# A change to a kernel

A Trainium2 kernel in Tile. Each change is traced through the code before it is run; then its result is given, and at the end why.

## The inputs

From the reference program:

~~~python
D_MODEL = 1024
BATCH = 1
SEQ = 512
DEPTH = 1
MEM_LEN = 256
SSD_HEADS = 16
SSD_HEAD_DIM = 64
SSD_INNER = SSD_HEADS * SSD_HEAD_DIM
SSD_GROUPS = 2
SSD_HEADS_PER_GROUP = SSD_HEADS // SSD_GROUPS
SSD_STATE = 128
SSD_CONV = 4
SSD_CONV_DIM = SSD_INNER + 2 * SSD_GROUPS * SSD_STATE
SSD_CHUNK = 128
RET_HEADS = 8
RET_QK_DIM = 64
RET_V_DIM = 128
RET_QK = RET_HEADS * RET_QK_DIM
RET_INNER = RET_HEADS * RET_V_DIM
RET_CHUNK = 128
ROPE_BASE = 10000.0
MIX_WIDTH = SSD_INNER + RET_INNER
IN_SIZES = (SSD_INNER, SSD_CONV_DIM, SSD_HEADS, RET_QK, RET_QK, RET_INNER, RET_INNER)
IN_COLS = SSD_INNER + SSD_CONV_DIM + SSD_HEADS + 2 * RET_QK + 2 * RET_INNER
XATTN_HEADS = 4
XATTN_HEAD_DIM = D_MODEL // XATTN_HEADS
D_FF = 2752
FFN_CONV = 3
ALPHA = (2.0 * DEPTH) ** 0.25
BETA = (8.0 * DEPTH) ** -0.25
EPS = 1e-5
kernel_name = "hybrid_ssd_retention_deepnorm_layer"
_first_inputs = setup_inputs
_narrow_inputs = setup_inputs
~~~

The reference program's inputs, by name, type and shape:

~~~text
x: float32 [1, 512, 1024]
mem: float32 [1, 256, 1024]
w_in: float32 [1, 1024, 5648]
ssd_conv_w: float32 [1, 4, 1536]
ssd_conv_b: float32 [1, 1536]
ssd_dt_bias: float32 [1, 16]
ssd_a_log: float32 [1, 16]
ssd_d: float32 [1, 16]
ssd_norm_w: float32 [1, 1024]
ret_gn_w: float32 [1, 1024]
ret_gn_b: float32 [1, 1024]
w_mix_out: float32 [1, 2048, 1024]
ln1_g: float32 [1, 1024]
ln1_b: float32 [1, 1024]
w_xq: float32 [1, 1024, 1024]
w_xk: float32 [1, 1024, 1024]
w_xv: float32 [1, 1024, 1024]
w_xo: float32 [1, 1024, 1024]
ln2_g: float32 [1, 1024]
ln2_b: float32 [1, 1024]
w_ffn_up: float32 [1, 1024, 5504]
b_ffn_up: float32 [1, 5504]
ffn_conv_w: float32 [1, 3, 5504]
ffn_conv_b: float32 [1, 5504]
w_ffn_down: float32 [1, 2752, 1024]
ln3_g: float32 [1, 1024]
ln3_b: float32 [1, 1024]
~~~

## The kernel

This version passes the check below. Parts that the changes do not touch are left out, as marked.

~~~python
from contextlib import ExitStack
import concourse.bass as bass
import concourse.tile as tile
from concourse import mybir
from concourse._compat import with_exitstack
F32 = mybir.dt.float32
F32R = mybir.dt.float32r
AF = mybir.ActivationFunctionType
ALU = mybir.AluOpType
AX = mybir.AxisListType
P = 128
T = 512
NT = 4
D = 1024
KD = 8
EPS = 1e-5
ALPHA = 2.0 ** 0.25
NH = 16
RH = 8
# ... lines 20 to 26 stand in the diff
C_KDEC = C_SIN + 128
# ... lines 28 to 34 stand in the diff
def tile_layer(ctx, tc, wst, wdt, xt, xn, memt, rows, small_row, par, cst, mdec, out):
# ... lines 36 to 42 stand in the diff
    mm = ctx.enter_context(tc.tile_pool(name="mm", bufs=4, space=PS))
    ps = ctx.enter_context(tc.tile_pool(name="ps", bufs=4, space=PS))
    uid = [0]
    def nm(s):
        uid[0] += 1
        return f"{s}_{uid[0]}"
    def bank(pool=ps):
        return pool.tile([P, 512], F32, tag="b", name=nm("b"))
    def t2(dt=F32):
        return tmp.tile([P, 512], dt, tag="t2", name=nm("t2"))
# ... lines 53 to 59 stand in the diff
    tt, stt, ts = nc.vector.tensor_tensor, nc.vector.scalar_tensor_tensor, nc.vector.tensor_scalar
    gtt = nc.gpsimd.tensor_tensor
    mmul = nc.tensor.matmul
    def f(t):
        return t.bitcast(F32)
    class Stream:
        def __init__(self):
            self.n = 0
# ... lines 68 to 80 stand in the diff
            while self.n < self.total and self.n <= self.i + LOOK:
                self.push()
            h, l = self.q.pop(0)
            self.i += 1
            return h.rearrange("p (k f) -> p k f", k=n), l.rearrange("p (k f) -> p k f", k=n)
    W = Stream()
    def split_ps(src, h, l):
        nc.scalar.copy(out=h, in_=src)
        tt(out=l, in0=src, in1=f(h), op=sub)
    xT = [slot("x", [P, 4, T], F32R, 4) for _ in range(4)]
# ... lines 91 to 103 stand in the diff
    nc.scalar.dma_start(out=cs, in_=cst)
    ident = cs[:, C_ID:C_ID + P]
# ... lines 106 to 113 stand in the diff
    nc.vector.memset(epst, EPS)
    mhalf = cpool.tile([P, 8], F32, name="mhalf")
    nc.vector.memset(mhalf, -0.5)
    def bcast_row(src):
        r = slot("row", [P, 1024], F32, 2)
        nc.gpsimd.dma_start(out=r, in_=src.partition_broadcast(P))
        return r
    def rsqrt_eps(o, v, n):
        gtt(out=o, in0=v, in1=epst[:, :n], op=add)
        gtt(out=o, in0=o, in1=mhalf[:, :n], op=ALU.pow)
    def mm3(o, a, b, start, stop):
        mmul(o, lhsT=a[0], rhs=b[0], start=start, stop=False)
        mmul(o, lhsT=a[0], rhs=b[1], start=False, stop=False)
        mmul(o, lhsT=a[1], rhs=b[0], start=False, stop=stop)
    def feat_tile(src, n, o=None):
        wh, wl = W.get(8)
        if o is None:
            o = bank(mm)[:, :n]
        for k in range(KD):
            mm3(o, (wh[:, k, :], wl[:, k, :]), src(k), k == 0, k == KD - 1)
        return o
    def tok_half(lhs, nk, nt):
        bs = [bank(mm) for _ in range(nt)]
        for kp in range(0, nk, 2):
            wh, wl = W.get(2)
            for t in range(nt):
                for k in (kp, kp + 1):
                    a = lhs(k, t)
                    if a is None:
                        continue
                    mm3(bs[t], a, (wh[:a[0].shape[0], k - kp, :], wl[:a[0].shape[0], k - kp, :]),
                        k == 0, k == nk - 1 or lhs(k + 1, t) is None)
        return bs
# ... lines 147 to 155 stand in the diff
        w = [pr[:, P_CONV + 5 * i + j:P_CONV + 5 * i + j + 1] for j in range(5)]
        c = t2()
        nc.scalar.activation(out=c, in_=u, func=AF.Identity, bias=w[4], scale=w[3])
        for d in (1, 2, 3):
            stt(out=c[:, d:], in0=u[:, :T - d], scalar=w[3 - d], in1=c[:, d:], op0=mult, op1=add)
        nc.scalar.activation(out=o, in_=c, func=AF.Silu)
    for g in range(2):
        conv_silu(8 + g, BT[:, g, :])
    for g in range(2):
        conv_silu(10 + g, CT[:, g, :])
    for g in range(2):
        b = bank()
        for c in range(NT):
            nc.tensor.transpose(b[:, c * P:(c + 1) * P], BT[:, g, c * P:(c + 1) * P], ident)
        nc.vector.tensor_copy(out=Btm[:, :, g * P:(g + 1) * P], in_=b.rearrange("p (c n) -> p c n", c=NT))
    for half in range(2):
        xs = [t2() for _ in range(4)]
        for j in range(4):
            conv_silu(4 * half + j, xs[j])
        for c in range(NT):
            b = bank()
            for j in range(4):
# ... lines 178 to 247 stand in the diff
        for g in range(2):
            mmul(b[:, g * P:(g + 1) * P], lhsT=BT[:, g, tok], rhs=CT[:, g, tok], start=True, stop=True)
        cbm = t2()
        tt(out=cbm[:, :256].rearrange("p (g l) -> p g l", g=2),
           in0=b[:, :256].rearrange("p (g l) -> p g l", g=2),
           in1=triU.unsqueeze(1).to_broadcast([P, 2, P]), op=mult)
# ... lines 254 to 271 stand in the diff
                h = 4 * q + j
                mmul(yb[:, (h % 8) * 64:(h % 8 + 1) * 64], lhsT=es[:, j * P:(j + 1) * P],
                     rhs=xdt[:, h * 64:(h + 1) * 64], start=True, stop=True)
            if q % 2 == 1:
                tt(out=Xc[:, g * 512:(g + 1) * 512], in0=Xc[:, g * 512:(g + 1) * 512], in1=yb, op=add)
        if c > 0:
            for g in range(2):
                b = bank()
                mmul(b, lhsT=CT[:, g, tok], rhs=H[:, g * 512:(g + 1) * 512], start=True, stop=True)
                o = t2()
                tt(out=hv(o, 8), in0=hv(b, 8), in1=col(ev[:, 0, :], c, 8 * g, 8), op=mult)
                gtt(out=Xc[:, g * 512:(g + 1) * 512], in0=Xc[:, g * 512:(g + 1) * 512], in1=o, op=add)
        if c < NT - 1:
            gtt(out=hv(xdt), in0=hv(xdt), in1=col(ev[:, 1, :], c), op=mult)
            for g in range(2):
                b = bank()
                Hg = H[:, g * 512:(g + 1) * 512]
                mmul(b, lhsT=Btm[:, c, g * P:(g + 1) * P], rhs=xdt[:, g * 512:(g + 1) * 512], start=True, stop=True)
                if c == 0:
                    nc.scalar.copy(out=Hg, in_=b)
# ... lines 292 to 339 stand in the diff
            if scale is None:
# ... lines 341 to 432 stand in the diff
        st = stat(12)
        for n in range(2):
            nc.vector.bn_stats(out=st[:, 6 * n:6 * n + 6], in_=a[:, n * 512:(n + 1) * 512])
        mv = stat(2)
        nc.vector.bn_aggr(out=mv, in_=st.rearrange("p (a b) -> p a b", a=2))
        rs = stat(1)
        rsqrt_eps(rs, mv[:, 1:2], 1)
        stt(out=a, in0=a, scalar=mv[:, 0:1], in1=g_, op0=sub, op1=mult)
        stt(out=a, in0=a, scalar=rs, in1=b_, op0=mult, op1=add)
        if dst is None:
            nc.sync.dma_start(out=out[t * P:(t + 1) * P, :], in_=a)
            return
        for g in range(2):
            b = bank()
            for j in range(4):
                nc.tensor.transpose(b[:, j * P:(j + 1) * P], a[:, (4 * g + j) * P:(4 * g + j + 1) * P], ident)
            split_ps(b.rearrange("p (j t) -> p j t", j=4), dst[g][:, :, t * P:(t + 1) * P],
                     dst[2 + g][:, :, t * P:(t + 1) * P])
    lnrow = {}
    lnrow[0] = (bcast_row(rows[1:2, :]), bcast_row(rows[2:3, :]))
    xT = [slot("x", [P, 4, T], F32R, 4) for _ in range(4)]
    for t in range(NT):
# ... lines 455 to 461 stand in the diff
        nc.scalar.copy(out=h, in_=rv)
        tt(out=l, in0=rv, in1=f(h), op=sub)
        memk.append((h, l))
    def mk(k):
        return memk[k // 4][0][:, k % 4, :], memk[k // 4][1][:, k % 4, :]
    def m_lhs(k, t):
        h, l = mk(k)
        return h[:, t * P:(t + 1) * P], l[:, t * P:(t + 1) * P]
    KM = []
    for h in range(XH):
        b = bank(mm)
        for j in range(2):
            feat_tile(mk, 256, b[:, j * 256:(j + 1) * 256])
# ... lines 475 to 482 stand in the diff
    OT = [None] * 8
    def x_head(h):
# ... lines 485 to 491 stand in the diff
        pm = t2(), t2()
        for tp in range(2):
            b = bank()
            for i in range(2):
                t = 2 * tp + i
                for j in range(2):
                    mm3(b[:, i * 256:(i + 1) * 256],
                        (xq[j][:, 0, t * P:(t + 1) * P], xq[j][:, 1, t * P:(t + 1) * P]),
                        (KM[h][:, 0, j, :], KM[h][:, 1, j, :]), j == 0, j == 1)
            mx, nmx, sums = stat(2), stat(2), stat(2)
            nc.vector.reduce_max(out=mx, in_=b.rearrange("p (i m) -> p i m", i=2), axis=AX.X)
            ts(out=nmx, in0=mx, scalar1=-XSCALE, scalar2=None, op0=mult)
            for i in range(2):
                nc.scalar.activation(out=pm[tp][:, i * 256:(i + 1) * 256], in_=b[:, i * 256:(i + 1) * 256],
                                     func=AF.Exp, bias=nmx[:, i:i + 1], scale=XSCALE, accum_out=sums[:, i:i + 1])
            nc.vector.reciprocal(out=sums, in_=sums)
            for i in range(2):
                ts(out=pm[tp][:, i * 256:(i + 1) * 256], in0=pm[tp][:, i * 256:(i + 1) * 256],
                   scalar1=sums[:, i:i + 1], scalar2=None, op0=mult)
        for m in range(2):
            b = bank()
            for t in range(NT):
                o = (t % 2) * 256 + m * P
                nc.tensor.transpose(b[:, t * P:(t + 1) * P], pm[t // 2][:, o:o + P], ident)
            split_ps(b, pT[2 * m], pT[2 * m + 1])
        for j in range(2):
            d0 = h * 256 + j * P
            b = bank()
            for m in range(2):
                mm3(b, (VM[m][0][:, d0:d0 + P], VM[m][1][:, d0:d0 + P]), (pT[2 * m], pT[2 * m + 1]), m == 0, m == 1)
            o = big([P, 2, T], F32R)
            split_ps(b, o[:, 0, :], o[:, 1, :])
# ... lines 524 to 527 left out
    for n in range(2):
        into_acc(tok_half(tok2(lambda k: OT[k]), 6, NT), n, ALPHA)
    for n in range(2):
        into_acc(tok_half(tok2(lambda k: OT[6 + k]), 2, NT), n)
    xT = [slot("x", [P, 4, T], F32R, 4) for _ in range(4)]
    for t in range(NT):
        norm(1, t, xT)
    lnrow[2] = (bcast_row(rows[5:6, :]), bcast_row(rows[6:7, :]))
    ffp = pr[:, P_FF:P_FF + 5 * NFF].rearrange("p (i j) -> p i j", j=5)
    cw = [cpool.tile([P, NFF], F32, name=f"cw{i}") for i in range(3)]
    tt(out=cw[1], in0=ffp[:, :, 0], in1=ffp[:, :, 4], op=mult)
    tt(out=cw[2], in0=ffp[:, :, 1], in1=ffp[:, :, 4], op=mult)
    tt(out=cw[2], in0=cw[2], in1=cw[1], op=add)
    tt(out=cw[0], in0=ffp[:, :, 2], in1=ffp[:, :, 4], op=mult)
    tt(out=cw[0], in0=cw[0], in1=cw[2], op=add)
    tt(out=cw[0], in0=cw[0], in1=ffp[:, :, 3], op=add)
    fix = cpool.tile([P, NFF, 2], F32, name="fix")
    nc.vector.tensor_copy(out=fix[:, :, 0], in_=cw[2])
    nc.vector.tensor_copy(out=fix[:, :, 1], in_=cw[1])
    def ff_conv(i):
        u = feat_tile(xk, T)
        c = t2()
        nc.scalar.activation(out=c, in_=u, func=AF.Identity, bias=cw[0][:, i:i + 1], scale=ffp[:, i, 2:3])
        for d in (1, 2):
# ... lines 552 to 562 stand in the diff
            cu = ff_conv(2 * j + 1)
            n = P
        else:
            ca = ff_conv(42)
            cu = t2()
            nc.scalar.copy(out=cu[:64, :], in_=ca[64:, :])
            nc.scalar.activation(out=ca[:64, :], in_=ca[:64, :], func=AF.Silu)
            n = 64
        tt(out=ca[:n, :], in0=ca[:n, :], in1=cu[:n, :], op=mult)
        nc.scalar.copy(out=hd[:n, 0, :], in_=ca[:n, :])
        tt(out=hd[:n, 1, :], in0=ca[:n, :], in1=f(hd[:n, 0, :]), op=sub)
        return hd
    first = True
    for j0, j1 in ((0, 8), (8, 16), (16, 22)):
        hid = [hidden(j) for j in range(j0, j1)]
        def lhs(k, t):
# ... lines 579 to 582 left out
        for n in range(2):
            into_acc(tok_half(lhs, j1 - j0, NT), n, ALPHA if first else None)
        first = False
    for t in range(NT):
        norm(2, t, None)
def _feat(w, cols):
    import numpy as np
    w = w[:, cols]
    n = w.shape[1] // P
    return np.ascontiguousarray(w.reshape(KD, P, n, P).transpose(2, 1, 0, 3)).reshape(n, P, 1024)
def _tok(w, rows, cols):
    import numpy as np
    w = w[rows][:, cols]
    k = w.shape[0] // 256
    n = w.shape[1] // 512
    return np.ascontiguousarray(w.reshape(k, 2, P, n, 512).transpose(3, 0, 2, 1, 4)).reshape(n * k, P, 1024)
def _consts():
    import numpy as np
    f32 = np.float32
    i = np.arange(P)
    cst = np.zeros((P, C_W), f32)
    cst[:, C_ID:C_ID + P] = i[:, None] == i[None, :]
    cst[:, C_TRI:C_TRI + P] = i[:, None] <= i[None, :]
    cst[:, C_STR:C_STR + P] = i[:, None] > i[None, :]
    cst[:, C_ONE:C_ONE + P] = 1.0
    freqs = (f32(1.0) / (f32(10000.0) ** np.linspace(0.0, 1.0, 32, dtype=f32))).astype(f32)
    ang = (np.arange(T, dtype=f32)[:, None] * freqs[None, :]).astype(f32).astype(np.float64)
    cst[:, C_COS:C_COS + 128] = np.cos(ang).reshape(NT, P, 32).transpose(1, 0, 2).reshape(P, 128)
    cst[:, C_SIN:C_SIN + 128] = np.sin(ang).reshape(NT, P, 32).transpose(1, 0, 2).reshape(P, 128)
    lg = np.log1p(-np.exp2(-5.0 - np.arange(RH)))
    cst[:, C_KDEC:C_KDEC + 8] = 0.125 * np.exp((127 - i)[:, None] * lg)
    cst[:, C_G:C_G + 8] = np.exp((i + 1)[:, None] * lg)
    cst[:, C_G2:C_G2 + 8] = np.exp(2 * (i + 1)[:, None] * lg)
# ... lines 616 to 621 stand in the diff
    import numpy as np
    f32 = np.float32
    a = {k: np.asarray(v) for k, v in a.items()}
    wi, wo = a["w_in"][0], a["w_mix_out"][0]
# ... lines 626 to 639 stand in the diff
    g.append(_tok(a["w_xo"][0], slice(0, 768), every))
    g.append(_tok(a["w_xo"][0], slice(768, 1024), every))
    ug = []
    fcols = []
    for j in range(21):
        fcols.append(np.arange(P * j, P * j + P))
        fcols.append(np.arange(2752 + P * j, 2752 + P * j + P))
    fcols.append(np.concatenate([np.arange(2688, 2752), np.arange(5440, 5504)]))
    upg = _feat(up, np.concatenate(fcols))
    dnp = np.concatenate([dn, np.zeros((64, 1024), f32)], 0)
    g.append(upg[0:16])
    g.append(_tok(dnp, slice(0, 1024), every))
    g.append(upg[16:32])
    g.append(_tok(dnp, slice(1024, 2048), every))
    g.append(upg[32:])
    g.append(_tok(dnp, slice(2048, 2816), every))
    wst = np.concatenate(g, 0)
    par = np.zeros((P, P_W), f32)
    cw, cb = a["ssd_conv_w"][0], a["ssd_conv_b"][0]
    for i in range(12):
        for j in range(4):
            par[:, P_CONV + 5 * i + j] = cw[j, P * i:P * i + P]
        par[:, P_CONV + 5 * i + 4] = cb[P * i:P * i + P]
    par[:, P_GNW:P_GNW + 8] = a["ret_gn_w"][0].reshape(8, P).T
    par[:, P_GNB:P_GNB + 8] = a["ret_gn_b"][0].reshape(8, P).T
    fw = a["ffn_conv_w"][0]
    for i, cols in enumerate(fcols):
# ... lines 667 to 670 left out
    rows = np.concatenate([a[n] for n in ("ssd_norm_w", "ln1_g", "ln1_b", "ln2_g", "ln2_b", "ln3_g", "ln3_b")], 0)
    srow = np.concatenate([a[n] for n in ("ssd_dt_bias", "ssd_a_log", "ssd_d")], 1)
    x, mem = a["x"][0], a["mem"][0]
    cst, md = _consts()
    return {
        "wst": wst,
        "wdt": np.ascontiguousarray(wi[:, 2560:2576].reshape(KD, P, 16).transpose(1, 0, 2)).reshape(P, 128),
        "xt": np.ascontiguousarray(x.T.reshape(4, 2, P, T).transpose(0, 2, 1, 3)).reshape(4, P, 1024),
        "xn": np.ascontiguousarray(x),
        "memt": np.ascontiguousarray(mem.T.reshape(2, 4, P, 256).transpose(0, 2, 1, 3)).reshape(2, P, 1024),
        "rows": rows,
        "srow": srow,
        "par": par,
        "cst": cst,
        "mdec": md,
    }
def kernel(**inputs):
    import numpy as np
# ... lines 689 to 692 left out
    for name, v in _pack(inputs).items():
        arrays[f"in_{name}"] = v
        args.append(nc.dram_tensor(f"in_{name}", v.shape, mybir.dt.from_np(v.dtype), kind="ExternalInput").ap())
    args.append(nc.dram_tensor("out_y", (T, D), F32, kind="ExternalOutput").ap())
# ... lines 697 to 699 left out
    return np.asarray(r.results[0]["out_y"]).reshape(1, T, D)
~~~

## The check

Each version is built for the chip and then run in the instruction-level simulator with its race detector on. The run must end, and the outputs must be finite and agree with the reference within bounds. A version can fail by a data race, a semaphore race, a deadlock, NaN or inf, wrong values, a read of memory that it has not written, or a refusal by the build. The simulator fills memory that was never written with NaN and refuses most reads of bytes that still belong to an earlier tile. Tile gives a tile its slot at its first write; tiles of one tag take their slots in the order in which the code first writes them, while other ready work may be reordered; a deadlock over slots is found when the kernel is built. The race detector takes semaphore waits and drains, with what follows from them, as order. Queue order serves between TensorE's matmuls and transposes, except in the row-tile case below; on another engine it does not order a compute instruction's write after an earlier compute instruction's read, whatever the distance. It also counts as data races, when nothing orders them, two engines on one PSUM bank and 32-partition quadrant, reads included; two matmuls from different row tiles of one tiling mode into one bank and quadrant; and two Pool instructions in which different Q7 cores both read or both write the same 16 partitions, the cores being counted from each operand's start partition. A wait on an engine's compute instruction covers its earlier compute instructions. Most reads of SBUF or PSUM bytes last written under another tensor's name are refused, padding included.

## Change 1, to the kernel above

~~~diff
--- before.py
+++ after.py
@@ -20,7 +20,9 @@
 XH = 4
 XSCALE = 256 ** -0.5
 NFF = 43
-LOOK = 4
+LOOK = 3
+RAW = 2
+NS = 20
 C_ID, C_TRI, C_STR, C_ONE = 0, 128, 256, 384
 C_COS = 512
 C_SIN = C_COS + 128
@@ -28,7 +30,9 @@
 C_G = C_KDEC + 8
 C_G2 = C_G + 8
 C_RD = C_G2 + 8
-C_W = C_RD + 4
+C_SELC = C_RD + 4
+C_SELH = C_SELC + 4
+C_W = C_SELH + 16
 P_CONV, P_GNW, P_GNB, P_FF = 0, 60, 68, 76
 P_W = P_FF + NFF * 5
 @with_exitstack
@@ -36,7 +40,7 @@
     nc = tc.nc
     PS = bass.MemoryType.PSUM
     cpool = ctx.enter_context(tc.tile_pool(name="cpool", bufs=1))
-    ring = ctx.enter_context(tc.tile_pool(name="ring", bufs=5))
+    ring = ctx.enter_context(tc.tile_pool(name="ring", bufs=4))
     act = ctx.enter_context(tc.tile_pool(name="act", bufs=4))
     tmp = ctx.enter_context(tc.tile_pool(name="tmp", bufs=8))
     sm = ctx.enter_context(tc.tile_pool(name="sm", bufs=4))
@@ -53,7 +57,7 @@
     def slot(tag, shape, dt=F32, bufs=None):
         return act.tile(shape, dt, tag=tag, name=nm(tag), bufs=bufs)
     def big(shape, dt=F32):
-        return slot("s", shape, dt, 9)
+        return slot("s", shape, dt, NS)
     def stat(n):
         return sm.tile([P, n], F32, tag=f"s{n}", name=nm("st"))
     mult, add, sub = ALU.mult, ALU.add, ALU.subtract
@@ -68,13 +72,15 @@
             self.i = 0
             self.q = []
             self.total = wst.shape[0]
-        def push(self):
-            r = ring.tile([P, 1024], F32, tag="raw", name=nm("raw"), bufs=3)
-            nc.sync.dma_start(out=r, in_=wst[self.n])
+        def push(self, parts=1):
+            r = ring.tile([P, 1024], F32, tag="raw", name=nm("raw"), bufs=RAW)
             h = ring.tile([P, 1024], F32R, tag="wh", name=nm("wh"))
             l = ring.tile([P, 1024], F32R, tag="wl", name=nm("wl"))
-            nc.scalar.copy(out=h, in_=r)
-            tt(out=l, in0=r, in1=f(h), op=sub)
+            for i in range(parts):
+                c = slice(i * 1024 // parts, (i + 1) * 1024 // parts)
+                nc.sync.dma_start(out=r[:, c], in_=wst[self.n][:, c])
+                nc.scalar.copy(out=h[:, c], in_=r[:, c])
+                tt(out=l[:, c], in0=r[:, c], in1=f(h[:, c]), op=sub)
             self.q.append((h, l))
             self.n += 1
         def get(self, n):
@@ -91,13 +97,18 @@
     def xk(k):
         return xT[k // 4][:, k % 4, :], xT[2 + k // 4][:, k % 4, :]
     for j in range(4):
-        r = ring.tile([P, 1024], F32, tag="raw", name=nm("raw"), bufs=3)
-        nc.sync.dma_start(out=r, in_=xt[j])
+        r = ring.tile([P, 1024], F32, tag="raw", name=nm("raw"), bufs=RAW)
         rv = r.rearrange("p (k t) -> p k t", k=2)
+        xv = xt[j].rearrange("p (k t) -> p k t", k=2)
         h = xT[j // 2][:, 2 * (j % 2):2 * (j % 2) + 2, :]
         l = xT[2 + j // 2][:, 2 * (j % 2):2 * (j % 2) + 2, :]
-        nc.scalar.copy(out=h, in_=rv)
-        tt(out=l, in0=rv, in1=f(h), op=sub)
+        n = 2 if j == 0 else 1
+        step = 2 // n
+        for i in range(0, 2, step):
+            nc.scalar.dma_start(out=rv[:, i:i + step], in_=xv[:, i:i + step])
+            nc.scalar.copy(out=h[:, i:i + step], in_=rv[:, i:i + step])
+            tt(out=l[:, i:i + step], in0=rv[:, i:i + step], in1=f(h[:, i:i + step]), op=sub)
+        W.push(n)
     cs = cpool.tile([P, C_W], F32, name="cs")
     pr = cpool.tile([P, P_W], F32, name="pr")
     nc.scalar.dma_start(out=pr, in_=par)
@@ -106,8 +117,12 @@
     triU = cs[:, C_TRI:C_TRI + P]
     strict = cs[:, C_STR:C_STR + P]
     ones = cs[:, C_ONE:C_ONE + P]
-    strict_r = cpool.tile([P, P], F32R, name="strict_r")
-    nc.vector.tensor_copy(out=strict_r, in_=strict)
+    sel_c = cs[:, C_SELC:C_SELC + 4]
+    sel_h = cs[:, C_SELH:C_SELH + 16]
+    selc_r = cpool.tile([P, NT], F32R, name="selc_r")
+    nc.vector.tensor_copy(out=selc_r, in_=sel_c)
+    selh_r = cpool.tile([P, 16], F32R, name="selh_r")
+    nc.vector.tensor_copy(out=selh_r, in_=sel_h)
     srow = cpool.tile([P, 48], F32, name="srow")
     nc.gpsimd.dma_start(out=srow, in_=small_row.partition_broadcast(P))
     epst = cpool.tile([P, 8], F32, name="epst")
@@ -147,9 +162,155 @@
     def x_lhs(k, t):
         h, l = xk(k)
         return h[:, t * P:(t + 1) * P], l[:, t * P:(t + 1) * P]
-    BT = slot("bc", [P, 2, T], F32, 4)
-    CT = slot("bc", [P, 2, T], F32, 4)
-    Btm = slot("bc", [P, NT, 256], F32, 4)
+    QK = [big([P, 2, 512]) for _ in range(NT)]
+    V = [big([P, 1024]) for _ in range(NT)]
+    for which in range(2):
+        for t, b in enumerate(tok_half(x_lhs, KD, NT)):
+            c_ = cs[:, C_COS + 32 * t:C_COS + 32 * t + 32].unsqueeze(1).to_broadcast([P, 16, 32])
+            s_ = cs[:, C_SIN + 32 * t:C_SIN + 32 * t + 32].unsqueeze(1).to_broadcast([P, 16, 32])
+            pc, pn = t2(), t2()
+            bv = b.rearrange("p (h e) -> p h e", e=32)
+            tt(out=pc.rearrange("p (h e) -> p h e", e=32), in0=bv, in1=c_, op=mult)
+            tt(out=pn.rearrange("p (h e) -> p h e", e=32), in0=bv, in1=s_, op=mult)
+            o = QK[t][:, which, :].rearrange("p (h s e) -> p h s e", h=RH, s=2)
+            pcv = pc.rearrange("p (h s e) -> p h s e", h=RH, s=2)
+            pnv = pn.rearrange("p (h s e) -> p h s e", h=RH, s=2)
+            gtt(out=o[:, :, 0, :], in0=pcv[:, :, 0, :], in1=pnv[:, :, 1, :], op=sub)
+            gtt(out=o[:, :, 1, :], in0=pnv[:, :, 0, :], in1=pcv[:, :, 1, :], op=add)
+    wd = cpool.tile([P, 128], F32, name="wd")
+    nc.gpsimd.dma_start(out=wd, in_=wdt)
+    wdh = cpool.tile([P, KD, 16], F32R, name="wdh")
+    wdl = cpool.tile([P, KD, 16], F32R, name="wdl")
+    wdv = wd.rearrange("p (k f) -> p k f", k=KD)
+    nc.scalar.copy(out=wdh, in_=wdv)
+    tt(out=wdl, in0=wdv, in1=f(wdh), op=sub)
+    b = bank()
+    for t in range(NT):
+        for k in range(KD):
+            mm3(b[:, t * 16:(t + 1) * 16], x_lhs(k, t), (wdh[:, k, :], wdl[:, k, :]), k == 0, k == KD - 1)
+    def s64(name):
+        return cpool.tile([P, 64], F32, name=name)
+    def hb(ap16):
+        return ap16.unsqueeze(1).to_broadcast([P, NT, 16])
+    def v4(t):
+        return t.rearrange("p (c h) -> p c h", c=NT)
+    dtmp = t2()
+    du, de, dn, d1, d2, d3 = [dtmp[:, 64 * i:64 * i + 64] for i in range(6)]
+    tt(out=v4(du), in0=v4(b[:, :64]), in1=hb(srow[:, 0:16]), op=add)
+    ts(out=dn, in0=du, scalar1=-1.0, scalar2=None, op0=mult)
+    tt(out=dn, in0=dn, in1=du, op=ALU.min)
+    nc.scalar.activation(out=de, in_=dn, func=AF.Exp)
+    ts(out=d1, in0=de, scalar1=2.0, scalar2=None, op0=add)
+    nc.vector.reciprocal(out=d1, in_=d1)
+    tt(out=d1, in0=d1, in1=de, op=mult)
+    tt(out=d2, in0=d1, in1=d1, op=mult)
+    ts(out=d3, in0=d2, scalar1=2.0 / 17, scalar2=2.0 / 15, op0=mult, op1=add)
+    for j in (13, 11, 9, 7, 5, 3, 1):
+        tt(out=d3, in0=d3, in1=d2, op=mult)
+        ts(out=d3, in0=d3, scalar1=2.0 / j, scalar2=None, op0=add)
+    tt(out=d3, in0=d3, in1=d1, op=mult)
+    dt = s64("dt")
+    stt(out=dt, in0=du, scalar=0.0, in1=d3, op0=ALU.max, op1=add)
+    ah = cpool.tile([P, 16], F32, name="ah")
+    nc.scalar.activation(out=ah, in_=srow[:, 16:32], func=AF.Exp)
+    av = cpool.tile([P, 128], F32, name="av")
+    for j in range(2):
+        stt(out=v4(av[:, 64 * j:64 * j + 64]), in0=v4(dt), scalar=-1.0, in1=hb(ah), op0=mult, op1=mult)
+    b = bank()
+    for j, m in enumerate((triU, strict, ones)):
+        mmul(b[:, j * 64:(j + 1) * 64], lhsT=m, rhs=av[:, :64], start=True, stop=True)
+    ev = cpool.tile([P, 3, 64], F32, name="ev")
+    nc.scalar.activation(out=ev, in_=b[:, :192].rearrange("p (j x) -> p j x", j=3), func=AF.Exp)
+    b = bank()
+    mmul(b[:, :P], lhsT=av, rhs=triU, start=True, stop=True)
+    cum = cpool.tile([P, P], F32R, name="cum")
+    nc.scalar.copy(out=cum, in_=b[:, :P])
+    tt(out=cum[64:], in0=b[64:, :P], in1=f(cum[64:]), op=sub)
+    ncum = cpool.tile([P, NT, P], F32R, name="ncum")
+    stt(out=ncum, in0=f(cum).unsqueeze(1).to_broadcast([P, NT, P]), scalar=-1.0,
+        in1=sel_c.unsqueeze(2).to_broadcast([P, NT, P]), op0=mult, op1=mult)
+    cumd = [slot("acc", [P, 8, P], F32R, 4) for _ in range(2)]
+    for g in range(2):
+        tt(out=cumd[g], in0=f(cum).unsqueeze(1).to_broadcast([P, 8, P]),
+           in1=sel_h[:, 8 * g:8 * g + 8].unsqueeze(2).to_broadcast([P, 8, P]), op=mult)
+    for n in range(2):
+        for t, b in enumerate(tok_half(x_lhs, KD, NT)):
+            eng = nc.scalar.copy if t % 2 else nc.vector.tensor_copy
+            eng(out=V[t][:, n * 512:(n + 1) * 512], in_=b)
+    def hv(t, n=16):
+        return t.rearrange("p (h e) -> p h e", h=n)
+    def col(v, c, h0=0, n=16, w=64):
+        return v[:, c * 16 + h0:c * 16 + h0 + n].unsqueeze(2).to_broadcast([P, n, w])
+    maskdec = slot("row", [P, 8, P], F32, 2)
+    nc.gpsimd.dma_start(out=maskdec, in_=mdec)
+    R = cpool.tile([P, 4, P], F32, name="R")
+    YT = [big([P, 2, T]) for _ in range(4)]
+    def ret_chunk(c):
+        q_, k_ = QK[c][:, 0, :], QK[c][:, 1, :]
+        QT, KT = t2(), t2()
+        for src, dst in ((q_, QT), (k_, KT)):
+            b = bank()
+            for j in range(4):
+                nc.tensor.transpose(b[:, j * P:(j + 1) * P], src[:, j * P:(j + 1) * P], ident)
+            (nc.scalar.copy if src is q_ else nc.vector.tensor_copy)(out=dst, in_=b)
+        st8 = stat(48)
+        mv = stat(16)
+        yb = [None, None]
+        for g in range(2):
+            sT = t2()
+            b = bank()
+            for j in range(4):
+                r0 = 64 * g
+                sl = slice(j * P, (j + 1) * P)
+                mmul(b[:, j * P:(j + 1) * P], lhsT=KT[r0:r0 + 64, sl], rhs=QT[r0:r0 + 64, sl], start=True, stop=True)
+            tt(out=hv(sT, 4), in0=hv(b, 4), in1=maskdec[:, 4 * g:4 * g + 4, :], op=mult)
+            yb[g] = bank()
+            for j in range(4):
+                h = 2 * j + g
+                r0 = 64 * g
+                sl = slice(j * P, (j + 1) * P)
+                o = yb[g][:, j * P:(j + 1) * P]
+                mmul(o, lhsT=sT[:, j * P:(j + 1) * P], rhs=V[c][:, h * P:(h + 1) * P], start=True, stop=c == 0)
+                if c > 0:
+                    mmul(o, lhsT=QT[r0:r0 + 64, sl], rhs=R[r0:r0 + 64, h // 2, :], start=False, stop=True)
+                nc.vector.bn_stats(out=st8[:, 6 * h:6 * h + 6], in_=o)
+                nc.vector.bn_aggr(out=mv[:, 2 * h:2 * h + 2], in_=st8[:, 6 * h:6 * h + 6])
+        if c < NT - 1:
+            kd = t2()
+            gtt(out=hv(kd, 8), in0=hv(k_, 8), in1=cs[:, C_KDEC:C_KDEC + 8].unsqueeze(2).to_broadcast([P, 8, 64]), op=mult)
+            b = bank()
+            for h in range(RH):
+                r0 = 64 * (h % 2)
+                mmul(b[r0:r0 + 64, (h // 2) * P:(h // 2 + 1) * P], lhsT=kd[:, h * 64:(h + 1) * 64],
+                     rhs=V[c][:, h * P:(h + 1) * P], start=True, stop=True)
+            bv = b.rearrange("p (j e) -> p j e", j=4)
+            if c == 0:
+                nc.scalar.copy(out=R, in_=bv)
+            else:
+                tt(out=R, in0=R, in1=cs[:, C_RD:C_RD + 4].unsqueeze(2).to_broadcast([P, 4, P]), op=mult)
+                tt(out=R, in0=R, in1=bv, op=add)
+        mvv = mv.rearrange("p (h s) -> p h s", s=2)
+        rs, nb = stat(8), stat(8)
+        gtt(out=rs, in0=mvv[:, :, 1], in1=cs[:, C_G2:C_G2 + 8], op=mult)
+        rsqrt_eps(rs, rs, 8)
+        gtt(out=rs, in0=rs, in1=cs[:, C_G:C_G + 8], op=mult)
+        for g in range(2):
+            yn = t2()
+            for j in range(4):
+                h = 2 * j + g
+                ts(out=yn[:, j * P:(j + 1) * P], in0=yb[g][:, j * P:(j + 1) * P], scalar1=mvv[:, h, 0:1],
+                   scalar2=rs[:, h:h + 1], op0=sub, op1=mult)
+            b = bank()
+            for j in range(4):
+                nc.tensor.transpose(b[:, j * P:(j + 1) * P], yn[:, j * P:(j + 1) * P], ident)
+            for j in range(2):
+                nc.scalar.copy(out=YT[2 * g + j][:, :, c * P:(c + 1) * P],
+                               in_=b[:, 256 * j:256 * j + 256].rearrange("p (j t) -> p j t", j=2))
+    for c in range(NT):
+        ret_chunk(c)
+    BT = big([P, 2, T])
+    CT = big([P, 2, T])
+    Btm = big([P, NT, 256])
     X = [big([P, 1024]) for _ in range(NT)]
     def conv_silu(i, o):
         u = feat_tile(xk, T)
@@ -178,70 +339,11 @@
                 nc.tensor.transpose(b[:, j * P:(j + 1) * P], xs[j][:, c * P:(c + 1) * P], ident)
             eng = nc.scalar.copy if c % 2 else nc.vector.tensor_copy
             eng(out=X[c][:, half * 512:(half + 1) * 512], in_=b)
-    Z = [big([P, 1024]) for _ in range(NT)]
-    for n in range(2):
-        for t, b in enumerate(tok_half(x_lhs, KD, NT)):
-            nc.scalar.activation(out=Z[t][:, n * 512:(n + 1) * 512], in_=b, func=AF.Silu)
-    wd = cpool.tile([P, 128], F32, name="wd")
-    nc.scalar.dma_start(out=wd, in_=wdt)
-    wdh = cpool.tile([P, KD, 16], F32R, name="wdh")
-    wdl = cpool.tile([P, KD, 16], F32R, name="wdl")
-    wdv = wd.rearrange("p (k f) -> p k f", k=KD)
-    nc.scalar.copy(out=wdh, in_=wdv)
-    tt(out=wdl, in0=wdv, in1=f(wdh), op=sub)
-    b = bank()
-    for t in range(NT):
-        for k in range(KD):
-            mm3(b[:, t * 16:(t + 1) * 16], x_lhs(k, t), (wdh[:, k, :], wdl[:, k, :]), k == 0, k == KD - 1)
-    def s64(name):
-        return cpool.tile([P, 64], F32, name=name)
-    def hb(ap16):
-        return ap16.unsqueeze(1).to_broadcast([P, NT, 16])
-    def v4(t):
-        return t.rearrange("p (c h) -> p c h", c=NT)
-    du, de, dn = s64("du"), s64("de"), s64("dn")
-    tt(out=v4(du), in0=v4(b[:, :64]), in1=hb(srow[:, 0:16]), op=add)
-    ts(out=dn, in0=du, scalar1=-1.0, scalar2=None, op0=mult)
-    tt(out=dn, in0=dn, in1=du, op=ALU.min)
-    nc.scalar.activation(out=de, in_=dn, func=AF.Exp)
-    d1, d2, d3 = s64("d1"), s64("d2"), s64("d3")
-    ts(out=d1, in0=de, scalar1=2.0, scalar2=None, op0=add)
-    nc.vector.reciprocal(out=d1, in_=d1)
-    tt(out=d1, in0=d1, in1=de, op=mult)
-    tt(out=d2, in0=d1, in1=d1, op=mult)
-    ts(out=d3, in0=d2, scalar1=2.0 / 17, scalar2=2.0 / 15, op0=mult, op1=add)
-    for j in (13, 11, 9, 7, 5, 3, 1):
-        tt(out=d3, in0=d3, in1=d2, op=mult)
-        ts(out=d3, in0=d3, scalar1=2.0 / j, scalar2=None, op0=add)
-    tt(out=d3, in0=d3, in1=d1, op=mult)
-    dt = s64("dt")
-    stt(out=dt, in0=du, scalar=0.0, in1=d3, op0=ALU.max, op1=add)
-    ah = cpool.tile([P, 16], F32, name="ah")
-    nc.scalar.activation(out=ah, in_=srow[:, 16:32], func=AF.Exp)
-    av = s64("av")
-    stt(out=v4(av), in0=v4(dt), scalar=-1.0, in1=hb(ah), op0=mult, op1=mult)
-    avh = cpool.tile([P, 64], F32R, name="avh")
-    avl = s64("avl")
-    nc.vector.tensor_copy(out=avh, in_=av)
-    tt(out=avl, in0=av, in1=f(avh), op=sub)
-    b = bank()
-    for j, m in enumerate((triU, strict, ones)):
-        mmul(b[:, j * 64:(j + 1) * 64], lhsT=m, rhs=av, start=True, stop=True)
-    ev = cpool.tile([P, 3, 64], F32, name="ev")
-    nc.scalar.activation(out=ev, in_=b[:, :192].rearrange("p (j x) -> p j x", j=3), func=AF.Exp)
     norm_w = bcast_row(rows[0:1, :])
-    maskdec = slot("row", [P, 8, P], F32, 2)
-    nc.gpsimd.dma_start(out=maskdec, in_=mdec)
-    H = slot("bc", [P, 1024], F32, 4)
-    yssd = []
-    def hv(t, n=16):
-        return t.rearrange("p (h e) -> p h e", h=n)
-    def col(v, c, h0=0, n=16, w=64):
-        return v[:, c * 16 + h0:c * 16 + h0 + n].unsqueeze(2).to_broadcast([P, n, w])
-    last_ssd = [None]
+    H = big([P, 1024])
     def ssd_chunk(c):
         tok = slice(c * P, (c + 1) * P)
-        Xc, Zc = X[c], Z[c]
+        Xc = X[c]
         xdt = slot("acc", [P, 1024], F32, 4)
         tt(out=hv(xdt), in0=hv(Xc), in1=col(dt, c), op=mult)
         b = bank()
@@ -254,18 +356,14 @@
         gtt(out=hv(Xc), in0=hv(Xc), in1=srow[:, 32:48].unsqueeze(2).to_broadcast([P, 16, 64]), op=mult)
         yb = None
         for q in range(4):
-            rh, rl = t2(F32R), t2(F32R)
-            trib = triU.unsqueeze(1).to_broadcast([P, 4, P])
-            gtt(out=hv(rh, 4), in0=trib, in1=col(f(avh), c, 4 * q, 4, P), op=mult)
-            gtt(out=hv(rl, 4), in0=trib, in1=col(avl, c, 4 * q, 4, P), op=mult)
+            g = q // 2
             sg = bank()
-            mmul(sg, lhsT=strict_r, rhs=rh, start=True, stop=False)
-            mmul(sg, lhsT=strict_r, rhs=rl, start=False, stop=True)
+            mmul(sg, lhsT=selc_r[:, c:c + 1].to_broadcast([P, P]), rhs=cumd[g][:, 4 * (q % 2):4 * (q % 2) + 4, :], start=True, stop=False)
+            mmul(sg, lhsT=ncum[:, c, :], rhs=selh_r[:, 4 * q:4 * q + 4].unsqueeze(2).to_broadcast([P, 4, P]), start=False, stop=True)
             es = t2()
             nc.scalar.activation(out=es, in_=sg, func=AF.Exp)
-            g = q // 2
-            tt(out=hv(es, 4), in0=hv(es, 4),
-               in1=cbm[:, g * P:(g + 1) * P].unsqueeze(1).to_broadcast([P, 4, P]), op=mult)
+            stt(out=hv(es, 4), in0=hv(es, 4), scalar=1.0,
+                in1=cbm[:, g * P:(g + 1) * P].unsqueeze(1).to_broadcast([P, 4, P]), op0=ALU.min, op1=mult)
             if q % 2 == 0:
                 yb = bank()
             for j in range(4):
@@ -292,48 +390,50 @@
                 else:
                     gtt(out=hv(Hg, 8), in0=hv(Hg, 8), in1=col(ev[:, 2, :], c, 8 * g, 8), op=mult)
                     tt(out=Hg, in0=Hg, in1=b, op=add)
-        tt(out=Xc, in0=Xc, in1=Zc, op=mult)
-        ss = stat(2)
-        for g in range(2):
-            nc.scalar.activation(out=Zc[:, g * 512:(g + 1) * 512], in_=Xc[:, g * 512:(g + 1) * 512],
-                                 func=AF.Square, accum_out=ss[:, g:g + 1])
-        rs = stat(2)
-        ts(out=rs, in0=ss, scalar1=1.0 / 512, scalar2=None, op0=mult)
-        rsqrt_eps(rs, rs, 2)
-        for g in range(2):
-            stt(out=Xc[:, g * 512:(g + 1) * 512], in0=Xc[:, g * 512:(g + 1) * 512], scalar=rs[:, g:g + 1],
-                in1=norm_w[:, g * 512:(g + 1) * 512], op0=mult, op1=mult)
-        yh, yl = big([P, 8, P], F32R), big([P, 8, P], F32R)
-        for g in range(2):
-            b = bank()
-            for j in range(4):
-                nc.tensor.transpose(b[:, j * P:(j + 1) * P], Xc[:, (4 * g + j) * P:(4 * g + j + 1) * P], ident)
-            split_ps(b.rearrange("p (j t) -> p j t", j=4), yh[:, 4 * g:4 * g + 4, :], yl[:, 4 * g:4 * g + 4, :])
-        yssd.append((yh, yl))
     for c in range(NT):
         ssd_chunk(c)
-    QK = [slot("qk", [P, 2, 512], F32, 4) for _ in range(NT)]
-    for which in range(2):
-        for t, b in enumerate(tok_half(x_lhs, KD, NT)):
-            c_ = cs[:, C_COS + 32 * t:C_COS + 32 * t + 32].unsqueeze(1).to_broadcast([P, 16, 32])
-            s_ = cs[:, C_SIN + 32 * t:C_SIN + 32 * t + 32].unsqueeze(1).to_broadcast([P, 16, 32])
-            pc, pn = t2(), t2()
-            bv = b.rearrange("p (h e) -> p h e", e=32)
-            tt(out=pc.rearrange("p (h e) -> p h e", e=32), in0=bv, in1=c_, op=mult)
-            tt(out=pn.rearrange("p (h e) -> p h e", e=32), in0=bv, in1=s_, op=mult)
-            o = QK[t][:, which, :].rearrange("p (h s e) -> p h s e", h=RH, s=2)
-            pcv = pc.rearrange("p (h s e) -> p h s e", h=RH, s=2)
-            pnv = pn.rearrange("p (h s e) -> p h s e", h=RH, s=2)
-            gtt(out=o[:, :, 0, :], in0=pcv[:, :, 0, :], in1=pnv[:, :, 1, :], op=sub)
-            gtt(out=o[:, :, 1, :], in0=pnv[:, :, 0, :], in1=pcv[:, :, 1, :], op=add)
-    V = [slot("bc", [P, 1024], F32, 4) for _ in range(NT)]
-    for n in range(2):
-        for t, b in enumerate(tok_half(x_lhs, KD, NT)):
-            eng = nc.scalar.copy if t % 2 else nc.vector.tensor_copy
-            eng(out=V[t][:, n * 512:(n + 1) * 512], in_=b)
     acc = [slot("acc", [P, 1024], F32, 4) for _ in range(NT)]
     for t in range(NT):
         tc.keep_in_program_order(nc.gpsimd.dma_start(out=acc[t], in_=xn[t * P:(t + 1) * P, :]))
+    def twice_silu(b):
+        o = t2()
+        nc.scalar.activation(out=o, in_=b, func=AF.Tanh, scale=0.5)
+        stt(out=o, in0=o, scalar=1.0, in1=b, op0=add, op1=mult)
+        return o
+    yret = [None] * 8
+    for j in range(8):
+        sg = twice_silu(feat_tile(xk, T))
+        y = YT[2 * (j % 2) + j // 4][:, (j // 2) % 2, :]
+        ts(out=y, in0=y, scalar1=pr[:, P_GNW + j:P_GNW + j + 1], scalar2=pr[:, P_GNB + j:P_GNB + j + 1],
+           op0=mult, op1=add)
+        stt(out=sg, in0=sg, scalar=0.5, in1=y, op0=mult, op1=mult)
+        yr = big([P, 2, T], F32R)
+        nc.scalar.copy(out=yr[:, 0, :], in_=sg)
+        tt(out=yr[:, 1, :], in0=sg, in1=f(yr[:, 0, :]), op=sub)
+        yret[j] = yr
+    yssd = []
+    for n in range(2):
+        zs = tok_half(x_lhs, KD, NT)
+        for t, b in enumerate(zs):
+            sz = twice_silu(b)
+            Xh = X[t][:, n * 512:(n + 1) * 512]
+            gtt(out=Xh, in0=Xh, in1=sz, op=mult)
+            ss = stat(1)
+            junk = t2()
+            nc.scalar.activation(out=junk, in_=Xh, func=AF.Square, accum_out=ss)
+            rs = stat(1)
+            ts(out=rs, in0=ss, scalar1=1.0 / 2048, scalar2=None, op0=mult)
+            rsqrt_eps(rs, rs, 1)
+            ts(out=rs, in0=rs, scalar1=0.5, scalar2=None, op0=mult)
+            stt(out=Xh, in0=Xh, scalar=rs, in1=norm_w[:, n * 512:(n + 1) * 512], op0=mult, op1=mult)
+    for t in range(NT):
+        ys = slot("x", [P, 2, 8, P], F32R, 4)
+        for g in range(2):
+            b = bank()
+            for j in range(4):
+                nc.tensor.transpose(b[:, j * P:(j + 1) * P], X[t][:, (4 * g + j) * P:(4 * g + j + 1) * P], ident)
+            split_ps(b.rearrange("p (j t) -> p j t", j=4), ys[:, 0, 4 * g:4 * g + 4, :], ys[:, 1, 4 * g:4 * g + 4, :])
+        yssd.append(ys)
     def into_acc(bs, n, scale=None):
         for t, b in enumerate(bs):
             a = acc[t][:, n * 512:(n + 1) * 512]
@@ -341,92 +441,14 @@
                 tt(out=a, in0=a, in1=b, op=add)
             else:
                 stt(out=a, in0=a, scalar=scale, in1=b, op0=mult, op1=add)
-    for n in range(2):
-        into_acc(tok_half(lambda k, t: (yssd[t][0][:, k, :], yssd[t][1][:, k, :]), KD, NT), n, ALPHA)
-    R = cpool.tile([P, 4, P], F32, name="R")
-    YT = [big([P, 2, T]) for _ in range(4)]
-    def ret_chunk(c):
-        q_, k_ = QK[c][:, 0, :], QK[c][:, 1, :]
-        QT, KT = t2(), t2()
-        for src, dst in ((q_, QT), (k_, KT)):
-            b = bank()
-            for j in range(4):
-                nc.tensor.transpose(b[:, j * P:(j + 1) * P], src[:, j * P:(j + 1) * P], ident)
-            (nc.scalar.copy if src is q_ else nc.vector.tensor_copy)(out=dst, in_=b)
-        st8 = stat(48)
-        mv = stat(16)
-        yb = [None, None]
-        for g in range(2):
-            sT = t2()
-            b = bank()
-            for j in range(4):
-                r0 = 64 * g
-                sl = slice(j * P, (j + 1) * P)
-                mmul(b[:, j * P:(j + 1) * P], lhsT=KT[r0:r0 + 64, sl], rhs=QT[r0:r0 + 64, sl], start=True, stop=True)
-            tt(out=hv(sT, 4), in0=hv(b, 4), in1=maskdec[:, 4 * g:4 * g + 4, :], op=mult)
-            yb[g] = bank()
-            for j in range(4):
-                h = 2 * j + g
-                r0 = 64 * g
-                sl = slice(j * P, (j + 1) * P)
-                o = yb[g][:, j * P:(j + 1) * P]
-                mmul(o, lhsT=sT[:, j * P:(j + 1) * P], rhs=V[c][:, h * P:(h + 1) * P], start=True, stop=c == 0)
-                if c > 0:
-                    mmul(o, lhsT=QT[r0:r0 + 64, sl], rhs=R[r0:r0 + 64, h // 2, :], start=False, stop=True)
-                nc.vector.bn_stats(out=st8[:, 6 * h:6 * h + 6], in_=o)
-                nc.vector.bn_aggr(out=mv[:, 2 * h:2 * h + 2], in_=st8[:, 6 * h:6 * h + 6])
-        if c < NT - 1:
-            kd = t2()
-            gtt(out=hv(kd, 8), in0=hv(k_, 8), in1=cs[:, C_KDEC:C_KDEC + 8].unsqueeze(2).to_broadcast([P, 8, 64]), op=mult)
-            b = bank()
-            for h in range(RH):
-                r0 = 64 * (h % 2)
-                mmul(b[r0:r0 + 64, (h // 2) * P:(h // 2 + 1) * P], lhsT=kd[:, h * 64:(h + 1) * 64],
-                     rhs=V[c][:, h * P:(h + 1) * P], start=True, stop=True)
-            bv = b.rearrange("p (j e) -> p j e", j=4)
-            if c == 0:
-                nc.scalar.copy(out=R, in_=bv)
-            else:
-                tt(out=R, in0=R, in1=cs[:, C_RD:C_RD + 4].unsqueeze(2).to_broadcast([P, 4, P]), op=mult)
-                tt(out=R, in0=R, in1=bv, op=add)
-        mvv = mv.rearrange("p (h s) -> p h s", s=2)
-        rs, nb = stat(8), stat(8)
-        gtt(out=rs, in0=mvv[:, :, 1], in1=cs[:, C_G2:C_G2 + 8], op=mult)
-        rsqrt_eps(rs, rs, 8)
-        gtt(out=rs, in0=rs, in1=cs[:, C_G:C_G + 8], op=mult)
-        for g in range(2):
-            yn = t2()
-            for j in range(4):
-                h = 2 * j + g
-                ts(out=yn[:, j * P:(j + 1) * P], in0=yb[g][:, j * P:(j + 1) * P], scalar1=mvv[:, h, 0:1],
-                   scalar2=rs[:, h:h + 1], op0=sub, op1=mult)
-            b = bank()
-            for j in range(4):
-                nc.tensor.transpose(b[:, j * P:(j + 1) * P], yn[:, j * P:(j + 1) * P], ident)
-            for j in range(2):
-                nc.scalar.copy(out=YT[2 * g + j][:, :, c * P:(c + 1) * P],
-                               in_=b[:, 256 * j:256 * j + 256].rearrange("p (j t) -> p j t", j=2))
-    for c in range(NT):
-        ret_chunk(c)
-    yret = [None] * 8
-    for j in range(8):
-        b = feat_tile(xk, T)
-        sg = t2()
-        nc.scalar.activation(out=sg, in_=b, func=AF.Silu)
-        y = YT[2 * (j % 2) + j // 4][:, (j // 2) % 2, :]
-        ts(out=y, in0=y, scalar1=pr[:, P_GNW + j:P_GNW + j + 1], scalar2=pr[:, P_GNB + j:P_GNB + j + 1],
-           op0=mult, op1=add)
-        tt(out=sg, in0=sg, in1=y, op=mult)
-        yr = slot("qk", [P, 2, T], F32R, 4) if j % 2 == 0 else big([P, 2, T], F32R)
-        nc.scalar.copy(out=yr[:, 0, :], in_=sg)
-        tt(out=yr[:, 1, :], in0=sg, in1=f(yr[:, 0, :]), op=sub)
-        yret[j] = yr
     def tok2(src):
         def lhs(k, t):
             return src(k)[:, 0, t * P:(t + 1) * P], src(k)[:, 1, t * P:(t + 1) * P]
         return lhs
     for n in range(2):
-        into_acc(tok_half(tok2(lambda k: yret[k]), KD, NT), n)
+        into_acc(tok_half(tok2(lambda k: yret[k]), KD, NT), n, ALPHA)
+    for n in range(2):
+        into_acc(tok_half(lambda k, t: (yssd[t][:, 0, k, :], yssd[t][:, 1, k, :]), KD, NT), n)
     def norm(i, t, dst):
         g_, b_ = lnrow[i]
         a = acc[t]
@@ -455,7 +477,7 @@
         norm(0, t, xT)
     memk = []
     for j in range(2):
-        r = ring.tile([P, 1024], F32, tag="raw", name=nm("raw"), bufs=3)
+        r = ring.tile([P, 1024], F32, tag="raw", name=nm("raw"), bufs=RAW)
         nc.sync.dma_start(out=r, in_=memt[j])
         h, l = big([P, 4, 256], F32R), big([P, 4, 256], F32R)
         rv = r.rearrange("p (k m) -> p k m", k=4)
@@ -475,8 +497,7 @@
         km = big([P, 2, 512], F32R)
         split_ps(b, km[:, 0, :], km[:, 1, :])
         KM.append(km.rearrange("p a (j m) -> p a j m", j=2))
-    VM = [slot("bc", [P, 2, 1024], F32R, 4)[:, :, :] if False else
-          (slot("bc", [P, 1024], F32R, 4), slot("bc", [P, 1024], F32R, 4)) for _ in range(2)]
+    VM = [(big([P, 1024], F32R), big([P, 1024], F32R)) for _ in range(2)]
     for n in range(2):
         for t, b in enumerate(tok_half(m_lhs, KD, 2)):
             split_ps(b, VM[t][0][:, n * 512:(n + 1) * 512], VM[t][1][:, n * 512:(n + 1) * 512])
@@ -485,7 +506,7 @@
         xq = []
         for j in range(2):
             b = feat_tile(xk, T)
-            q = slot("qk", [P, 2, T], F32R, 4)
+            q = big([P, 2, T], F32R)
             split_ps(b, q[:, 0, :], q[:, 1, :])
             xq.append(q)
         pT = [t2(F32R) for _ in range(4)]
@@ -552,11 +573,8 @@
             stt(out=c[:, d:], in0=u[:, :T - d], scalar=ffp[:, i, 2 - d:3 - d], in1=c[:, d:], op0=mult, op1=add)
         tt(out=c[:, 0:2], in0=c[:, 0:2], in1=fix[:, i, :], op=sub)
         return c
-    tags = ["s"] * 9 + ["qk"] * 4 + ["bc"] * 4
-    nb = {"s": 9, "qk": 4, "bc": 4}
-    order = [tags[(7 * i) % 17] for i in range(17)]
     def hidden(j):
-        hd = slot(order[j % 17], [P, 2, T], F32R, nb[order[j % 17]])
+        hd = big([P, 2, T], F32R)
         if j < 21:
             ca = ff_conv(2 * j)
             nc.scalar.activation(out=ca, in_=ca, func=AF.Silu)
@@ -616,6 +634,9 @@
     for j in range(4):
         cst[:64, C_RD + j] = np.exp(128 * lg[2 * j])
         cst[64:, C_RD + j] = np.exp(128 * lg[2 * j + 1])
+    part = i % 64
+    cst[:, C_SELC:C_SELC + 4] = (part // 16)[:, None] == np.arange(4)[None, :]
+    cst[:, C_SELH:C_SELH + 16] = (part % 16)[:, None] == np.arange(16)[None, :]
     md = 0.125 * np.exp(-(i + 1)[:, None, None] * lg[None, [0, 2, 4, 6, 1, 3, 5, 7], None]) * (i[:, None, None] <= i[None, None, :])
     return cst, md.astype(f32)
 def _pack(a):
@@ -626,14 +647,14 @@
     up, dn = a["w_ffn_up"][0], a["w_ffn_down"][0]
     every = slice(None)
     g = []
+    g.append(_tok(wi, every, slice(2576, 3600)))
+    g.append(_tok(wi, every, slice(3600, 4624)))
     g.append(_feat(wi, slice(2048, 2560)))
     g.append(_feat(wi, slice(1024, 2048)))
+    g.append(_feat(wi, slice(4624, 5648)))
     g.append(_tok(wi, every, slice(0, 1024)))
-    g.append(_tok(wi, every, slice(2576, 3600)))
-    g.append(_tok(wi, every, slice(3600, 4624)))
+    g.append(_tok(wo, slice(1024, 2048), every))
     g.append(_tok(wo, slice(0, 1024), every))
-    g.append(_feat(wi, slice(4624, 5648)))
-    g.append(_tok(wo, slice(1024, 2048), every))
     g.append(_feat(a["w_xk"][0], every))
     g.append(_tok(a["w_xv"][0], every, every))
     g.append(_feat(a["w_xq"][0], every))
~~~

### Trace

1. Hunks in order.
- Constants: LOOK 3, RAW 2, NS 20; `cs` gains 20 columns.
- `ring` bufs 5 to 4; `big` has 20 slots; tags "bc" and "qk" vanish.
- `push(parts)` splits the DMA; the x load moves to the scalar queue with `W.push(n)` on each trip.
- Retention (QK, V, `ret_chunk`) and the dt block move ahead of SSD.
- New tiles: `selc_r`, `selh_r`, `av` [P,128], `cum`, `ncum`, `cumd` (tag "acc").
- The segment sum becomes two selector matmuls, then Exp, then a min with 1.
- Gates use `twice_silu`; `ys` takes tag "x"; the mix order swaps; `_pack` is reordered.

2. Weight ring, four "wh" slots. Four pushes (tiles 0 to 3) come before the first get. Get i=0 tests `self.n <= self.i + LOOK`: 4 <= 3 is false, so there is no push. Get i=1 pushes tile 4, which needs the slot of tile 0. The matmuls of tile 0 are all written before that get. The live set is tiles i to i+3, four in four slots. "raw" alternates x and weight tiles in two slots, and each is freed by its copy and its `tt`.

3. Pack order against gets: QK 8 tiles (2576:3600), V 8, B/C 4, xs 8, gate 8 (4624:5648), z 8, `wo[1024:2048]` for `yret`, `wo[0:1024]` for `yssd`. The dt block uses `wdt` and takes no get. The code consumes in that same order. ALPHA moves to the first `into_acc`, which is now the `yret` one, so it is applied once per half.

4. SBUF per partition. Before: wh and wl 40 KiB, raw 12, x 32, "s" 36, "bc" 16, "qk" 16, acc 16, row 8, sum 176. After: 32, 8, 32, 80, 16, 8, sum 176. In `cpool`, removed: `strict_r` 512, six s64 tiles 1536, `avh` and `avl` 512, old `av` 256, total 2816 B. Added: `av` 512, `cum` 512, `ncum` 2048, two selectors at most 128, `cs` 80, about 3280 B. Growth is under 0.5 KiB.

5. Tag "s", 20 slots. QK 4, V 4 and YT 4 make 12, and QK and V die after `ret_chunk`. In SSD: YT 4, BT, CT, Btm, X 4, H, which is 12. Gate stage: YT 4, X 4, `yret` 8, which is 16. Cross-attention: memk 4, KM 4, VM 4, xq 2, OT up to 8. Is that 22? memk is last read in the VM `tok_half`, before `x_head`, so the peak is at most 18. The FFN holds 8. The calls to `x_head` are left out.

6. Tag "acc", 4 slots. `cumd[0]` and `cumd[1]` hold two until chunk 3, and `xdt` rotates through the other two. The four `acc` DMAs are written after SSD and wait for those releases. Nothing in SSD reads `acc`, so no cycle forms among the tiles. Tag "x": `ys` is 2·8·128·4 = 8 KiB, the same size. Its first write follows the last `tok_half(x_lhs...)`, which releases the old xT. Tag "row": `maskdec` dies after retention, and `norm_w` after the z stage, before the `lnrow` pairs.

7. Layout of `cum`. `av` holds the same 64 columns twice. `mmul(b[:, :P], lhsT=av, rhs=triU)` gives b[m, l] = sum over s <= l of av[s, m]. The copy writes all 128 rows as the high part, and `tt(out=cum[64:], ...)` replaces rows 64 to 127 by the low part. It has one PSUM input, and all operands start at partition 64. Row p belongs to chunk (p%64)//16 and head p%16, which matches `part // 16` and `part % 16`.

8. Segment matmuls. The first gives sg[s, j, l] = sum over p of selc[p,c]·cum[p,l]·selh[p,h] = cum_{c,h}[l], with h = 8g + 4(q%2) + j = 4q + j. For q=3 that is heads 12 to 15 of `cumd[1][:, 4:8]`. The second adds −cum_{c,h}[s]. For s <= l this is the sum over s < s' <= l, as in the old form. All four float32r operands are written under their own names before the read. `selc_r[:, c:c + 1].to_broadcast([P, P])` is a zero-step stationary operand, and `selh_r` a zero-step moving one. Whether TensorE accepts such steps in float32r, the Trainium skill does not say, so this stays open as a possible refusal.

9. Does the upper triangle overflow? The old `strict_r` against `triU` product gave exactly 0 for s > l. Now sg = cum[l] − cum[s] there, with av = −dt·exp(a_log) negative, so sg is positive: the sum of dt·A over l < s' <= s. The largest entry is l=0, s=127, a sum of 127 terms. `nc.scalar.activation(out=es, in_=sg, func=AF.Exp)` has no clamp before it. fp32 exp overflows past 88.7, which needs a mean dt·A above 0.70 for one head in one chunk. dt is softplus of a projection of x plus `dt_bias`. With A up to 16, a mean dt of 0.044 suffices; with A = 1, softplus(0) = 0.69 sits at the edge, and spread in the projection raises the mean. The input draw is left out, so the sizes of A and dt are not shown. Among 16 heads and 4 chunks one entry over 88.7 is likely.

10. What follows the inf? The `stt` reads `es`, takes `min(es, 1.0)` = 1, and multiplies by `cbm`, which `triU` has zeroed for s > l. The result is 0, so the final values would be right. The inf still sits in `es` between the activation and the `stt`, which is an inf on the way. The min was placed after the Exp and does not keep the tile finite.

11. Gates. `twice_silu` gives (tanh(b/2) + 1)·b = 2·silu(b), and the 0.5 in the `stt` restores it. For z, Xh is doubled and ss is quadrupled; ss/2048 is the mean over 512, and rs·0.5 cancels the doubling. `b` is the single PSUM input of the `stt`, and Tile orders it after the activation through `o`.

12. Moved reads. `maskdec`, `R`, `hv`, `col` and `cs` are written or defined before `ret_chunk`. The dt temporaries share `dtmp`, and each slice is written before it is read. `wd` is a plain fp32 DMA on gpsimd. In `ret_chunk(0)` the banks b, yb0, b, yb1, the kd bank and the transposes need at most yb0, yb1 and one more of four "ps" slots.

13. Weighing. Slots, space, order of weights and algebra close on the lines above. A refusal of the zero-step matmul operands would come first, but no stated rule supports it. The overflow of step 9 does not depend on the schedule, only on the size of dt·A, and arises in `ssd_chunk(0)`. If the inputs keep the sum under 88.7, or the transient inf goes unflagged, the version should pass, the min and the zeros of `cbm` closing it. The forecast is an inf in `es`.

Verdict before the run: it produces NaN or inf (chance of passing: 40 in 100).

### Result

The version produced NaN or inf.

~~~text
NonfiniteError: dt.float32@b_285_1789_set:[[512, 128], [1, 512]]_acted has 1684 nonfinite elements, 2.569580078125%
~~~

## Trying a fix

Steps 9 and 10 found it. Counting the nm calls makes b_285 the bank `sg` of q=0 in `ssd_chunk(0)`; its Exp gives the message's 1684 nonfinite elements of 128 by 512, 2.5696 percent. The min with 0 has to precede the Exp.

~~~diff
--- before.py
+++ after.py
@@ -362,5 +362,6 @@
             mmul(sg, lhsT=ncum[:, c, :], rhs=selh_r[:, 4 * q:4 * q + 4].unsqueeze(2).to_broadcast([P, 4, P]), start=False, stop=True)
             es = t2()
-            nc.scalar.activation(out=es, in_=sg, func=AF.Exp)
+            ts(out=es, in0=sg, scalar1=0.0, scalar2=None, op0=ALU.min)
+            nc.scalar.activation(out=es, in_=es, func=AF.Exp)
             stt(out=hv(es, 4), in0=hv(es, 4), scalar=1.0,
                 in1=cbm[:, g * P:(g + 1) * P].unsqueeze(1).to_broadcast([P, 4, P]), op0=ALU.min, op1=mult)
~~~

With the exponent at most 0, Exp stays finite at every entry. Where s <= l, `sg` is a sum of nonpositive terms, so the clamp changes only rounding; elsewhere `cbm` is zero. No tile or slot is added, and the new `ts` has one PSUM input. The other printed Exp calls have bounded arguments. What remains is a second fault in the later stages, which never ran: the gates, `ys` or the reordered mix, though the trace closes each of them. Chance of passing: 85 in 100.

The patched version passed the check.

The pass confirms that clamping `sg` before the Exp cures the overflow, and that nothing behind it fails the check; it was not run on a chip. All entries of the change stay, but the Exp now waits on one more VectorE instruction, and the later `ALU.min` is nearly redundant. "The other printed Exp calls have bounded arguments" is too strong: `ah` takes the Exp of `srow[:, 16:32]`, an input with no printed bound.

## Why change 1 failed

The deciding rule is the check's: a version fails by NaN or inf, and the message shows that it holds for an intermediate tile as well as for the outputs. Before the change the same Exp was protected by `strict_r` against `triU`, which left 0 for s > l. By the code's arithmetic only the checker objects: min(inf, 1.0) times the zeros of `cbm` gives 0; not run on a chip.

The trace in hindsight. Step 9 decided it, with the positive `sg` for s > l and no clamp before the Exp. It guessed the size of A ("up to 16"), the input draw being left out; step 5 rested on left-out `x_head` calls. Step 13's "arises in `ssd_chunk(0)`" is borne out: `xdt` is 282, `b` 283 and `cbm` 284, so 285 is that chunk's first `sg`. Step 10's right final values for the failing version are not run. The runs settle that the sums overflow, that the transient inf is flagged, and that the build accepts the zero-step matmul operands of step 8, which the patched version keeps.

To carry over. When a masked segment sum is rewritten as a difference of cumulative sums, check the sign and size of the masked-out entries at the input of the Exp. Where such an entry can exceed the range of the Exp, a min or a zero mask placed after the Exp leaves the inf in its output tile.
